# Layer mixing gated delta, latent attention and memory attention branches, with output norm

A Trainium2 kernel in Tile, and a series of changes to it. Each change is traced through the code, then its result is given.

The kernel runs one layer on 512 tokens: a two-direction gated delta branch of eight heads, a latent-attention branch and a memory-attention branch, then gates, branch products and a normalised output projection. Large products split each fp32 operand into a high and a low F32R half and add three TensorE products in PSUM, with weights passing through two-slot tags. In `middle`, `weave` interleaves generator chains (`preps`, `heads_in`, two lanes, `heads_out`) with products popped from `self.fill`, using a modelled clock `now`. TensorE executes in exactly the traced order there, while Tile may reorder ready work on the other engines and places the semaphores. Late loads such as `load_xa` and `load_xe` reuse the slots of tags whose earlier tiles are finished.

## The inputs

The reference program's inputs, by name, type and shape:

~~~text
x_prompt: float32 [1, 256, 1024]
x_sample: float32 [1, 256, 1024]
mem_prompt: float32 [1, 256, 1024]
mem_sample: float32 [1, 256, 1024]
attn_norm_gain: float32 [1, 1024]
w_in: float32 [1, 1024, 9952]
conv_w: float32 [1, 5, 3072]
a_log: float32 [1, 2, 8]
dt_bias: float32 [1, 2, 8]
gdn_norm_gain: float32 [1, 128]
q_norm_gain: float32 [1, 384]
w_q_up: float32 [1, 384, 1536]
kv_norm_gain: float32 [1, 256]
w_kv_up: float32 [1, 256, 2048]
mem_norm_gain: float32 [1, 1024]
w_mem_kv: float32 [1, 1024, 1024]
w_br_gdn: float32 [1, 1024, 1024]
w_br_mla: float32 [1, 1024, 1024]
w_br_mem: float32 [1, 512, 1024]
w_out: float32 [1, 1024, 1024]
final_norm_gain: float32 [1024]
~~~

## The kernel

This version passes the check below. Parts that the changes do not touch are left out, as marked.

~~~python
from contextlib import ExitStack
import numpy as np
import concourse.bass as bass
from concourse import mybir
F32 = mybir.dt.float32
F32R = mybir.dt.float32r
AF = mybir.ActivationFunctionType
ALU = mybir.AluOpType
AX = mybir.AxisListType
P = 128
T = 512
D = 1024
KD = D // P
EPS = 1e-6
NEG = -1e30
O_QKV, O_AB, O_ZG, O_CQ, O_CKV, O_ZM, O_QM, O_ZE, O_G = (
    0, 3072, 3104, 4128, 4512, 4832, 5856, 6368, 6880)
def _chunks(w):
    k, c = w.shape
    return np.ascontiguousarray(
        w.reshape(k // P, P, c // P, P).transpose(2, 1, 0, 3)).reshape(c // P, P, k)
def _pieces(w):
    k, c = w.shape
    return np.ascontiguousarray(
        w.reshape(k // 256, 2, P, c // 512, 512).transpose(3, 0, 2, 1, 4)).reshape(
            c // 512, k // 256, P, 1024)
# ... lines 27 to 56 left out
_CST, _OFF, _SUM = _consts()
def _rope_tables():
    half = 32
    inv = np.float32(10000.0) ** (-np.arange(half, dtype=np.float32) / np.float32(half))
    ang = np.arange(256, dtype=np.float32)[None, :] * inv[:, None].astype(np.float32)
    cos = np.tile(np.cos(ang.astype(np.float64)), (4, 1)).astype(np.float32)
    sin = np.tile(np.sin(ang.astype(np.float64)), (4, 1)).astype(np.float32)
    return np.stack([cos, sin], 1)
# ... lines 65 to 69 left out
    def fm(a):
        return np.ascontiguousarray(a.T.reshape(KD, P, T).transpose(1, 0, 2))
    def tm(a):
        return np.ascontiguousarray(a.reshape(4, P, D).transpose(1, 0, 2))
    def col(a):
        return np.ascontiguousarray(a.reshape(-1, P).T)
# ... lines 76 to 114 left out
C_KM, C_QKV, C_ZG, C_CQ, C_CKV, C_ZM, C_QM, C_ZE, C_G, C_BG, C_BM = (
    0, 4, 28, 36, 39, 41, 49, 53, 57, 81, 89)
def _finish(gen):
    while True:
        try:
            next(gen)
        except StopIteration as e:
            return e.value
class Layer:
    def __init__(self, tc, A):
        self.tc, self.nc, self.A = tc, tc.nc, A
    def pool(self, st, name, space=None, **kw):
        kw.update({"reuse_waits": "tile"} if space is None else {"space": space})
        return st.enter_context(self.tc.tile_pool(name=name, bufs=1, **kw))
    def ps_gm(self, name):
        return self.ps.tile([P, 512], F32, tag="gm", bufs=2, name=name)
    def ps_kk(self, name):
        return self.ps.tile([P, 512], F32, tag="kk", bufs=2, name=name)
    def ps_ms(self, par, name):
        return self.ps.tile([P, 512], F32, tag=f"ms{par}", bufs=2, name=name)
    def ta(self, name):
        return self.pk.tile([P, 512], F32, tag="ta", bufs=2, name=name)
    def tb(self, name):
        return self.pk.tile([P, 512], F32, tag="tb", bufs=2, name=name)
    def ct(self, name):
        return self.pk.tile([P, 512], F32, tag="ct", bufs=2, name=name)
    def s2(self, name, dt=F32):
        return self.pk.tile([P, 512], dt, tag="s2", bufs=5, name=name)
    def c(self, n):
        lo, hi = _OFF[n]
        return self.cst[:, lo:hi]
    def weight(self, src, n, name, pool=None):
        nc = self.nc
        raw = self.p0.tile([P, 1024], F32, tag="wr", bufs=2, name="wr_" + name)
        with self.tc.high_priority(offset=1000):
            d = nc.sync.dma_start(raw[:, :n], src)
        if name in ("vm5", "bg2"):
            self.after = d.ins
        kw = {} if pool else {"tag": "wh", "bufs": 2}
        hi = (pool or self.p0).tile([P, 1024], F32R, name="wh_" + name, **kw)
        nc.scalar.activation(hi[:, :n], raw[:, :n], AF.Copy)
        kw = {} if pool else {"tag": "wl", "bufs": 2}
        lo = (pool or self.p0).tile([P, 1024], F32R, name="wl_" + name, **kw)
        eng = nc.gpsimd if name[0] == "q" or name[:2] in ("g0", "g1") else nc.vector
        eng.tensor_tensor(lo[:, :n], raw[:, :n], hi[:, :n].bitcast(F32), op=ALU.subtract)
        return hi, lo
    def split(self, src, hi, lo, scale=1.0):
        nc = self.nc
        nc.scalar.activation(hi, src, AF.Copy, scale=scale)
        if isinstance(scale, float) and scale == 1.0:
            nc.vector.tensor_tensor(lo, src, hi.bitcast(F32), op=ALU.subtract)
        else:
            nc.vector.scalar_tensor_tensor(lo, src, scale, hi.bitcast(F32), ALU.mult, ALU.subtract)
    def gemm_fm(self, src, nk, xs, name, m=P, ps=None):
        return _finish(self.gemm(src, nk, xs, name, m, ps))
    def gemm(self, src, nk, xs, name, m=P, ps=None):
        nc = self.nc
        hi, lo = self.weight(src, nk * m, name)
        ps = self.ps_gm("gm_" + name) if ps is None else ps
        n = 0
        order = [(p, k) for p in ((hi, 0), (hi, 1), (lo, 0)) for k in range(nk)]
# ... lines 176 to 182 left out
        return ps
    def add_square(self, acc, src, k, eng=0):
        nc = self.nc
        if k == 0:
            nc.scalar.activation(acc, src, AF.Square)
        else:
            sq = self.ct("sq")
            nc.scalar.activation(sq, src, AF.Square)
            (nc.vector if eng else nc.gpsimd).tensor_tensor(acc, acc, sq, op=ALU.add)
    def mean_cols(self, acc, n, name):
        nc = self.nc
        ss = self.ps_kk("ss_" + name)
        for tb in range(4):
            nc.tensor.matmul(ss[:, tb:tb + 1], acc[:, tb * P:(tb + 1) * P], self.c("one"), start=True, stop=True)
        r = self.p0.tile([P, 4], F32, tag="c4", bufs=4, name="ms_" + name)
        nc.vector.tensor_scalar(r, ss[:, 0:4], 1.0 / n, EPS, ALU.mult, ALU.add)
        return r
    def rms_cols(self, acc, name):
        ms = self.mean_cols(acc, D, name)
        r = self.p0.tile([P, 4], F32, name="r_" + name)
        self.nc.gpsimd.tensor_tensor(r, ms, self.c("hf")[:, 0:4], op=ALU.pow)
        return r
    def bcast(self, r, ps):
        for tb in range(4):
            self.nc.tensor.matmul(ps[:, tb * P:(tb + 1) * P], r[:, tb:tb + 1].to_broadcast([P, P]),
                                  self.c("id"), start=True, stop=True)
    def attend(self, h, s, score, scale, vs, op, name):
# ... lines 210 to 216 left out
        mx = self.p0.tile([P, 2], F32, tag="c2", bufs=16, name="mx_" + name)
        nc.vector.tensor_reduce(mx, s3, axis=AX.X, op=ALU.max)
        nb = self.p0.tile([P, 2], F32, tag="c2", bufs=16, name="nb_" + name)
# ... lines 220 to 225 left out
        pt = self.pa.tile([P, 2, 256], F32, tag="pt", bufs=2, name="p_" + name)
        sm = self.p0.tile([P, 2], F32, tag="c2", bufs=16, name="sm_" + name)
# ... lines 228 to 230 left out
        rs = self.p0.tile([P, 2], F32, tag="c2", bufs=16, name="rs_" + name)
# ... lines 232 to 239 left out
        hi = self.pa.tile([P, 512], F32R, tag="ph", bufs=2, name="ph_" + name)
        lo = self.pa.tile([P, 512], F32R, tag="pl", bufs=2, name="pl_" + name)
# ... lines 242 to 248 left out
    def setup(self):
        nc, A = self.nc, self.A
        self.prm = self.p0.tile([P, A["prm"].shape[1]], F32, name="prm")
        pr = self.prm
        self.ag, self.mg = pr[:, 0:8], pr[:, 8:16]
        self.cw = pr[:, 16:136].rearrange("p (f k) -> p f k", k=5)
        self.alog, self.dtb = pr[:, 136:152], pr[:, 152:168]
        self.gg, self.qg, self.kg = pr[:, 168:169], pr[:, 169:172], pr[:, 172:174]
    def mem_v(self):
# ... lines 258 to 261 left out
        for k in range(8):
            hl = self.pk.tile([P, 2, 512], F32R, tag="kq", bufs=8, name=f"mh{k}")
            raw = self.pa.tile([P, 512], F32, tag="K", bufs=8, name=f"memT{k}")
# ... lines 265 to 278 left out
        self.cst = self.p0.tile([P, _CST.shape[1]], F32, name="cst")
# ... lines 280 to 282 left out
        for tb in range(4):
            hi = self.pa.tile([P, 512], F32R, tag="V", bufs=8, name=f"vmh{tb}")
            lo = self.pa.tile([P, 512], F32R, tag="V", bufs=8, name=f"vml{tb}")
# ... lines 286 to 288 left out
    def mem_k(self):
        nc, A, ms = self.nc, self.A, self.mem_xs
        bp = self.ps_kk("rmb")
        self.bcast(self.rm, bp)
        rb = self.s2("rmbs")
        nc.scalar.activation(rb, bp, AF.Copy)
        self.rb = rb
        self.km = []
    def mem_kt(self, h):
            nc, A, ms, rb = self.nc, self.A, self.mem_xs, self.rb
            ps = self.gemm_fm(A["w8"][C_KM + h], 8, ms, f"km{h}")
            kt = self.tb(f"kmt{h}")
            nc.vector.tensor_tensor(kt, ps, rb, op=ALU.mult)
            hi = self.pa.tile([P, 512], F32R, tag="K", bufs=8, name=f"kmh{h}")
            lo = self.pa.tile([P, 512], F32R, tag="K", bufs=8, name=f"kml{h}")
            self.split(kt, hi, lo)
            self.km.append((hi, lo))
    def x_norm(self):
# ... lines 307 to 309 left out
        for k in range(KD):
            hi = self.ph.tile([P, 512], F32R, name=f"hh{k}")
            lo = self.ph.tile([P, 512], F32R, name=f"hl{k}")
            tag, bufs = ("ql", 6) if k < 6 else ("Qn", 4)
            raw = self.pa.tile([P, 512], F32, tag=tag, bufs=bufs, name=f"xT{k}")
# ... lines 315 to 320 left out
    def x_split(self):
        nc = self.nc
        bp = self.ps_kk("rxb")
        self.bcast(self.rx, bp)
        rb = self.s2("rxbs")
        nc.scalar.activation(rb, bp, AF.Copy)
        for k, (hi, lo) in enumerate(self.h):
            raw = self.xT[k]
            (nc.gpsimd if k % 3 == 2 else nc.vector).tensor_tensor(raw, raw, rb, op=ALU.mult)
            self.split(raw, hi, lo, self.ag[:, k:k + 1])
    def mem_q(self, h):
        ps = self.gemm_fm(self.A["w8"][C_QM + h], 8, self.h, f"qm{h}")
        qh = self.pa.tile([P, 512], F32R, tag="Qn", bufs=4, name=f"qmh{h}")
        ql = self.pa.tile([P, 512], F32R, tag="Qn", bufs=4, name=f"qml{h}")
        self.split(ps, qh, ql)
        return qh, ql
# ... lines 337 to 349 left out
    def spill(self, src, dst, name, scale=1.0):
        t = self.ta("sp_" + name)
        self.nc.scalar.activation(t, src, AF.Copy, scale=scale)
        self.nc.scalar.dma_start(dst, t)
    def rotate(self, dst, src, table):
        n = table.shape[0]
        self.nc.vector.tensor_tensor(dst.rearrange("p (s t) -> p s t", s=2), src.rearrange("p (s t) -> p s t", s=2),
                                     table.unsqueeze(1).to_broadcast([n, 2, 256]), op=ALU.mult)
    def rope_key(self):
        nc, A = self.nc, self.A
        ps = self.gemm_fm(A["wkr"], 8, self.h, "kr", m=96)
        cs = self.pa.tile([P, 256], F32, name="cos")
        sn = self.pa.tile([P, 256], F32, name="sin")
# ... lines 363 to 374 left out
        self.ks1 = self.pa.tile([P, 512], F32R, name="ks1")
        self.ks2 = [self.pa.tile([P, 512], F32R, name=f"ks2{i}") for i in range(2)]
# ... lines 377 to 385 left out
        self.ab = self.p0.tile([P, 4, 32], F32, name="ab")
        nc.scalar.activation(self.ab, lp[:, 0:128].rearrange("p (t c) -> p t c", c=32), AF.Copy)
    def decay_a(self):
        nc = self.nc
        l3 = self.ab
        def sm(name):
            return self.p0.tile([P, 4, 16], F32, name=name)
# ... lines 393 to 398 left out
        ea = self.p0.tile([P, 16], F32, name="expa")
# ... lines 400 to 411 left out
    def decay_b(self):
        nc, g = self.nc, self.g
        sm = self.pa.tile([P, 2048], F32, tag="qs1", bufs=1, name="sum")
# ... lines 415 to 420 left out
        self.ngcl = self.p0.tile([P, 2, 4, 8], F32, name="ngcl")
# ... lines 422 to 439 left out
    def q_latent(self):
# ... lines 441 to 443 left out
        for f in range(3):
            ps = self.gemm_fm(A["w8"][C_CQ + f], 8, self.h, f"cq{f}")
            hi = self.pa.tile([P, 512], F32R, tag="ql", bufs=6, name=f"qlh{f}")
            lo = self.pa.tile([P, 512], F32R, tag="ql", bufs=6, name=f"qll{f}")
# ... lines 448 to 451 left out
        self.rq = self.p0.tile([P, 4], F32, name="rq")
        nc.gpsimd.tensor_tensor(self.rq, s4, self.c("hf")[:, 0:4], op=ALU.pow)
        nc.vector.tensor_scalar(self.rq, self.rq, float(192 ** -0.5), None, ALU.mult)
    def kv_latent(self):
# ... lines 456 to 465 left out
        rk = self.p0.tile([P, 4], F32, name="rk")
# ... lines 467 to 470 left out
        for f in range(2):
            nc.vector.tensor_tensor(kv[f], kv[f], bp, op=ALU.mult)
            hi = self.pa.tile([P, 512], F32R, name=f"klh{f}")
            lo = self.pa.tile([P, 512], F32R, name=f"kll{f}")
            self.split(kv[f], hi, lo)
            self.kl.append((hi, lo))
    def mla_rope(self, g):
# ... lines 478 to 480 left out
        qs1 = self.pa.tile([P, 4, 512], F32R, tag="qs1", bufs=1, name=f"qs1{g}")
        qs2 = self.pa.tile([P, 2, 512], F32R, tag="qs2", bufs=1, name=f"qs2{g}")
        for j, (p1, p2, op) in enumerate(((pa, pb, ALU.subtract), (pb, pa, ALU.add))):
# ... lines 484 to 487 left out
            hi = self.pa.tile([P, 512], F32R, tag="Qn", bufs=4, name=f"rh{g}{j}")
            lo = self.pa.tile([P, 512], F32R, tag="Qn", bufs=4, name=f"rl{g}{j}")
# ... lines 490 to 499 left out
    def mla_v(self, g):
# ... lines 501 to 503 left out
        for tb in range(4):
# ... lines 505 to 514 left out
            vh = self.pa.tile([P, 512], F32R, tag="V", bufs=8, name=f"vh{g}{tb}")
            vl = self.pa.tile([P, 512], F32R, tag="V", bufs=8, name=f"vl{g}{tb}")
            self.split(ps, vh, vl)
            vt.append((vh, vl))
    def mla_qk(self, hh, between):
        A = self.A
        r = []
        for w, nk, xs, n, tag, bufs in ((A["w2"], 2, self.kl, "kn", "K", 8), (A["w3"], 3, self.ql, "qn", "Qn", 4)):
            if n == "qn":
                between()
            ps = self.gemm_fm(w[hh], nk, xs, f"{n}{hh}")
            hi = self.pa.tile([P, 512], F32R, tag=tag, bufs=bufs, name=f"{n}h{hh}")
            lo = self.pa.tile([P, 512], F32R, tag=tag, bufs=bufs, name=f"{n}l{hh}")
            self.split(ps, hi, lo)
            r += [hi, lo]
        return r
# ... lines 531 to 561 left out
    def qkv_tile(self, h, part):
        nc, A = self.nc, self.A
        f = (8, 0, 16)[part] + h
        ps = yield from self.gemm(A["w8"][C_QKV + f], 8, self.h, f"qkv{f}")
        if part < 2:
            if part == 0:
                self.kq[h] = self.pk.tile([P, 2, 2, 256], F32, tag="kq", bufs=8, name=f"kq{h}")
            self.conv(ps, f, self.kq[h][:, :, part], f"{f}")
            return
        vf = self.s2(f"vf{h}")
        self.conv(ps, f, vf.rearrange("p (s t) -> p s t", s=2), f"{f}")
        self.vf = vf
    def v_tokens(self, h):
        nc, vf = self.nc, self.vf
        vp = self.ps_ms(0, f"vp{h}")
        for tb in range(4):
            nc.tensor.transpose(vp[:, tb * P:(tb + 1) * P], vf[:, tb * P:(tb + 1) * P], self.c("id"))
            yield 0.11
        vt = self.s2(f"vt{h}")
        nc.scalar.activation(vt, vp, AF.Copy)
        nc.scalar.dma_start(self.d_v[:, h], vt)
        self.v_done.add(h)
    def gdn_prep(self, g, kqs):
# ... lines 585 to 623 left out
        def col(n):
            return self.p0.tile([P, 16], F32, tag=n, bufs=2, name=f"{n}{g}")
# ... lines 626 to 629 left out
        cc = self.p0.tile([P, 2, 16], F32, tag="cc", bufs=2, name=f"cc{g}")
        for d in range(2):
            b = self.b2[:, :, 8 * d + h0:8 * d + h0 + 4].rearrange("p t h -> p h t")
            nc.vector.scalar_tensor_tensor(
                cc[:, d].rearrange("p (h t) -> p h t", h=4), rc.rearrange("p (h t) -> p h t", h=4), 0.5, b,
                ALU.mult, ALU.mult)
        nc.gpsimd.tensor_tensor(nk, k2, c("ph"), op=ALU.pow)
        nc.vector.tensor_scalar(nk, nk, 0.25, None, ALU.mult)
        self.cn[g] = cc, nk
        dd = self.pb.tile([P, 32, 32], F32, tag="blk", bufs=3, name=f"dd{g}")
        for d in range(2):
            t = self.tb(f"nd{g}{d}").rearrange("p (w i) -> p w i", i=32)
            nc.vector.scalar_tensor_tensor(t, eds[d], -1.0, cc[:, d].unsqueeze(2).to_broadcast([P, 16, 32]),
                                           ALU.mult, ALU.mult)
            if d == 0:
# ... lines 645 to 652 left out
        xx = self.pb.tile([P, 32, 32], F32, tag="blk", bufs=3, name=f"xx{g}")
        nc.vector.transpose(out=xx.rearrange("p i j -> p (i j)"), in_=dd.rearrange("p i j -> p (i j)"))
        tt = self.tt
        for i in range(1, 32):
            tm = self.pb.tile([P, 1024], F32, tag="blk", bufs=3, name=f"tm{g}")
            t3 = tm[:, 0:i * i].rearrange("p (a b) -> p a b", a=i)
            (nc.gpsimd if g else nc.vector).tensor_tensor(
                t3, xx[:, i:i + 1, 0:i].to_broadcast([P, i, i]), tt[:, 0:i, 0:i], op=ALU.mult)
            nc.vector.tensor_reduce(tt[:, 0:i, i], t3, axis=AX.X, op=ALU.add)
            if g:
                yield 0.0, 2.0 + 0.005 * i * i
        ts = self.pb.tile([P, 32, 32], F32, tag="blk", bufs=3, name=f"ts{g}")
        (nc.gpsimd if g else nc.vector).tensor_copy(ts, tt.rearrange("p c r -> p r c"))
        if g:
            yield 0.0, 4.0
        o1 = self.pb.tile([P, 32, 32], F32, tag="blk", bufs=3, name=f"o1{g}")
        nc.vector.transpose(out=o1.rearrange("p i j -> p (i j)"), in_=tt.rearrange("p i j -> p (i j)"))
        o2 = self.pb.tile([P, 32, 32], F32, tag="blk", bufs=3, name=f"o2{g}")
        nc.vector.transpose(out=o2.rearrange("p i j -> p (i j)"), in_=ts.rearrange("p i j -> p (i j)"))
        if g:
            yield 0.0, 4.0
        t32 = pg.tile([P, 16, 32], F32, tag="t32", bufs=2, name=f"t32{g}")
        y64 = pg.tile([P, 32, 64], F32, tag="y64", bufs=2, name=f"y64{g}")
        for a in range(4):
            r = slice(32 * a, 32 * a + 32)
            d = a % 2
            nc.vector.tensor_copy(t32[r], (o2 if d else o1)[r, :, 16 * d:16 * d + 16].rearrange("p i u -> p u i"))
            if g:
                yield 0.0, 1.5
        for d in range(2):
            u = slice(16 * d, 16 * d + 16)
            ysrc = o1 if d else o2
            for hf in range(2):
                nc.scalar.activation(y64[:, u, 32 * hf:32 * hf + 32], ysrc[:, :, u].rearrange("p i u -> p u i"),
                                     AF.Copy, scale=c("hm")[:, hf:hf + 1])
                if g:
                    yield 0.0, 2.5
        self.ready[g] = self.now + (10 if g else 74)
        return t32, y64, cc
    def decay_mats(self, hh):
        nc, pg = self.nc, self.pg
        r4 = self.d_r.rearrange("(d h c a) (s i) -> d h c a s i", d=2, h=8, c=2, s=2)
        es = []
        for d in range(2):
            e = pg.tile([P, 2, 384], F32, tag="e", bufs=6, name=f"e{hh}{d}")
            for s in range(2):
                src = r4[d, hh, d, :, s]
                nc.sync.dma_start(e[:, s, 0:256], src.unsqueeze(1).to_broadcast([4, 32, 256]))
                src = r4[d, hh, 1 - d, :, s, 128 * (1 - d):128 * (1 - d) + 128]
                nc.sync.dma_start(e[:, s, 256:384], src.unsqueeze(1).to_broadcast([4, 32, 128]))
            o = 128 if d else 0
            sg = -1 if d else 1
            for r in (slice(o, o + 128), slice(256, 384)):
                nc.gpsimd.affine_select(out=e[:, :, r], in_=e[:, :, r], pattern=[[0, 2], [sg, 128]],
                                        compare_op=ALU.is_ge, fill=NEG, base=0, channel_multiplier=-sg)
            for s in range(2):
                for cp in range(2):
                    cch = cp if d == 0 else 1 - cp
                    r = slice(0, 256) if cp == 0 else slice(256, 384)
                    nc.scalar.activation(e[:, s, r], e[:, s, r], AF.Exp,
                                         bias=self.ngcl[:, d, 2 * s + cch, hh:hh + 1])
            es.append(e)
        return es
    def gdn_in(self, hh):
        nc, pg = self.nc, self.pg
        cc, nk = self.cn[hh // 4]
        h = hh % 4
        kq = self.kq[hh]
        es = self.decay_mats(hh)
        vt = self.s2(f"vs{hh}")
        nc.sync.dma_start(vt, self.d_v[:, hh])
        v3 = vt.rearrange("p (t d) -> p t d", t=4)
        na = pg.tile([P, 2, 2, 384], F32, tag="na", bufs=3, name=f"na{hh}")
        hl = []
        for s in range(2):
            src = kq[:, s].rearrange("p a t -> p (a t)")
            hi = pg.tile([P, 512], F32R, tag="kh", bufs=2, name=f"kh{hh}{s}")
            nc.scalar.activation(hi, src, AF.Copy)
            lo = pg.tile([P, 512], F32R, tag="kl", bufs=2, name=f"kl{hh}{s}")
            nc.gpsimd.tensor_tensor(lo, src, hi.bitcast(F32), op=ALU.subtract)
            hl.append((hi, lo))
        yield 0.0, 6.0
        for s in range(2):
            pc = []
            hi, lo = hl[s]
            for cch in range(2):
                k = slice(cch * P, (cch + 1) * P)
                ps = self.ps_kk(f"kk{hh}{s}{cch}")
                for i, (a, b) in enumerate(((hi, hi), (hi, lo), (lo, hi))):
                    nc.tensor.matmul(ps, a[:, k], b, start=i == 0, stop=i == 2)
                pc.append(ps.rearrange("p (a t) -> p a t", a=2))
                yield 0.70, 6.0 * cch
            for a in range(2):
                for d in range(2):
                    for cp in range(2):
                        cch = cp if d == 0 else 1 - cp
                        w = 4 * h + 2 * s + cch
                        r = slice(256, 384) if cp else slice(0, 256)
                        kin = pc[cch][:, a] if cp == 0 else pc[cch][:, a, 128 * (1 - d):128 * (2 - d)]
                        out = es[d] if a else na[:, d]
                        nc.vector.scalar_tensor_tensor(out[:, s, r], es[d][:, s, r], cc[:, d, w:w + 1], kin,
                                                       ALU.mult, ALU.mult)
        nc.gpsimd.tensor_tensor(v3, v3, nk[:, 4 * h:4 * h + 4].unsqueeze(2).to_broadcast([P, 4, P]), op=ALU.mult)
        self.hd[hh] = na, es, vt
        yield 0.0, 3.0
    def gdn_solve(self, hh):
# ... lines 759 to 762 left out
        v4 = vt.rearrange("p (s c d) -> p s c d", s=2, c=2)
        def ncol(d, s, cch):
            cp = cch if d == 0 else 1 - cch
            return (256 if cp else (128 if d else 0))
        p1 = self.ps_ms(par, f"p1{hh}")
        for j in range(4):
            s, cch = j // 2, j % 2
            for m in range(2):
                for d in range(2):
                    f, sb = (2 * m + 1, 2 * m) if d else (2 * m, 2 * m + 1)
                    n0 = ncol(d, s, cch) + 32 * sb
                    nc.tensor.matmul(p1[32 * sb:32 * sb + 32, 32 * j:32 * j + 32],
                                     na[32 * f:32 * f + 32, d, s, n0:n0 + 32],
                                     t32[32 * f:32 * f + 32, 4 * h + j], start=True, stop=True)
        p1s = pg.tile([P, 128], F32, tag="p1", bufs=2, name=f"p1s{hh}")
        nc.scalar.activation(p1s, p1[:, 0:128], AF.Copy, scale=-1.0)
        yield 0.32, 5.0
        yp = self.ps_ms(par, f"yp{hh}")
        for j in range(4):
            for m in range(2):
                for d in range(2):
                    f, sb = (2 * m + 1, 2 * m) if d else (2 * m, 2 * m + 1)
                    nc.tensor.matmul(yp[32 * f:32 * f + 32, 32 * j:32 * j + 32],
                                     p1s[32 * sb:32 * sb + 32, 32 * j:32 * j + 32],
                                     y64[32 * sb:32 * sb + 32, 16 * d + 4 * h + j, 32 * (1 - d):32 * (1 - d) + 32],
                                     start=True, stop=True)
        for d in range(2):
            for m in range(2):
                f = 2 * m + 1 if d else 2 * m
                r = slice(32 * f, 32 * f + 32)
                dst = y64[r, 16 * d + 4 * h:16 * d + 4 * h + 4, 32 * (1 - d):32 * (1 - d) + 32]
                src = yp[r, 0:128].rearrange("p (j i) -> p j i", j=4)
                nc.scalar.activation(dst, src, AF.Copy)
        yield 0.32, 5.5
        ub = pg.tile([P, 2, 2, 2, P], F32, tag="ub", bufs=2, name=f"ub{hh}")
        self.ub_tiles += 1
        def half(d, first):
            return slice(64, 128) if (d == 1) == first else slice(0, 64)
        for cp in range(2):
            def vin(d, r):
                return v4[r, :, d if cp == 0 else 1 - d]
            if cp == 1:
                xp = self.ps_ms(par, f"x{hh}")
                x4 = xp.rearrange("p (d s e) -> p d s e", d=2, s=2)
                for d in range(2):
                    for s in range(2):
                        o = 0 if d else 128
                        nc.tensor.matmul(x4[:, d, s], na[:, d, s, o:o + 128], ub[:, d, s, 0],
                                         start=True, stop=True)
                for d in range(2):
                    nc.vector.tensor_tensor(v4[:, :, 1 - d], v4[:, :, 1 - d], x4[:, d], op=ALU.subtract)
                yield 0.9, 5.0
            up = self.ps_ms(par, f"u{hh}{cp}")
            u3 = up[:, 0:256].rearrange("p (s e) -> p s e", s=2)
            for s in range(2):
                for d in range(2):
                    r = half(d, True)
                    cch = cp if d == 0 else 1 - cp
                    nc.tensor.matmul(u3[r, s], y64[r, 16 * d + 4 * h + 2 * s + cch], vin(d, r)[:, s],
                                     start=True, stop=True)
            for d in range(2):
                r = half(d, True)
# ... lines 825 to 834 left out
            w2 = pg.tile([P, 2, P], F32, tag=f"w2{par}", bufs=1, name=f"w2{hh}{cp}")
# ... lines 836 to 841 left out
            for s in range(2):
                for d in range(2):
                    sb = half(d, False)
                    cch = cp if d == 0 else 1 - cp
                    nc.tensor.matmul(u3[sb, s], y64[sb, 16 * d + 4 * h + 2 * s + cch], w2[sb, s],
                                     start=True, stop=True)
            for d in range(2):
                sb = half(d, False)
                nc.scalar.activation(ub[sb, d, :, cp], u3[sb], AF.Copy)
            yield 0.58, 5.0
        self.ub[hh] = ub
    def gdn_out(self, hh):
        nc, pg, c = self.nc, self.pg, self.c
        par, kq = hh % 2, self.kq[hh]
        (na, es, vt), ub = self.hd[hh], self.ub[hh]
        op = self.ps_ms(par, f"o{hh}")
        o3 = op.rearrange("p (s t) -> p s t", s=2)
        for s in range(2):
            n = 0
            for d in range(2):
                for cp in range(2):
                    if cp == 0:
                        out, rhs = o3[:, s], es[d][:, s, 0:256]
                    else:
                        lo = 128 * (1 - d)
                        out, rhs = o3[:, s, lo:lo + 128], es[d][:, s, 256:384]
                    nc.tensor.matmul(out, ub[:, d, s, cp], rhs, start=n == 0, stop=n == 3)
                    n += 1
            yield 1.3, 0.0
        self.out = hh + 1
        og = self.ta(f"og{hh}")
        nc.sync.dma_start(og, self.d_z[:, hh])
        nc.vector.scalar_tensor_tensor(og, op, self.gg, og, ALU.mult, ALU.mult)
        sq = self.tb(f"sq{hh}")
        nc.scalar.activation(sq, op, AF.Square)
        nc.scalar.activation(kq[:, :, 1], kq[:, :, 1], AF.Square, scale=0.064)
        s3 = sq.rearrange("p (s t) -> p s t", s=2)
        nc.vector.tensor_tensor(s3, s3, kq[:, :, 1], op=ALU.add)
        yield 0.0, 9
        ssp = self.ps_ms(par, f"so{hh}")
        for tb in range(4):
            nc.tensor.matmul(ssp[:, tb:tb + 1], sq[:, tb * P:(tb + 1) * P], c("one"), start=True, stop=True)
        rr = self.p0.tile([P, 4], F32, tag="c4", bufs=4, name=f"ro{hh}")
        nc.vector.tensor_scalar(rr, ssp[:, 0:4], 1.0 / 128, 128 * EPS * EPS, ALU.mult, ALU.add)
        nc.gpsimd.tensor_tensor(rr, rr, c("hf")[:, 0:4], op=ALU.pow)
        if hh < 6:
            rt = self.tb(f"rt{hh}")
            nc.sync.dma_start(self.d_ro[hh].rearrange("(t p) -> p t", p=P), rr)
            nc.sync.dma_start(rt, self.d_ro[hh:hh + 1].to_broadcast([P, 512]))
            nc.gpsimd.tensor_tensor(og, og, rt, op=ALU.mult)
        else:
            yield 0.9, 6.0
            bp = self.ps_ms(par, f"rob{hh}")
            self.bcast(rr, bp)
            nc.vector.tensor_tensor(og, og, bp, op=ALU.mult)
        hl = self.pk.tile([P, 2, 512], F32R, tag="kq", bufs=8, name=f"xg{hh}")
        self.split(og, hl[:, 0], hl[:, 1], 0.5)
        self.xg[hh] = hl[:, 0], hl[:, 1]
    def silu2(self, dst, ps):
        self.nc.scalar.activation(dst, ps, AF.Tanh, scale=0.5)
        self.nc.vector.scalar_tensor_tensor(dst, dst, 1.0, ps, ALU.add, ALU.mult)
    def mla_gate(self, h):
        z = self.ta(f"za{h}")
        self.silu2(z, self.gemm_fm(self.A["w8"][C_ZM + h], 8, self.h, f"za{h}"))
        return z
    def z_tile(self, chunk, dst, o=None):
        nc = self.nc
        name = f"z{chunk}"
        ps = yield from self.gemm(self.A["w8"][chunk], 8, self.h, name)
        th = self.ct("zt_" + name)
        self.silu2(th, ps)
        if o is not None:
            t = self.ta("zo_" + name)
            nc.sync.dma_start(t, o)
            nc.gpsimd.tensor_tensor(th, th, t, op=ALU.mult)
        nc.sync.dma_start(dst, th)
    def gate(self, j, d):
        name = f"g{j}{d}"
        ps = yield from self.gemm(self.A["w8"][C_G + 8 * j + d], 8, self.h, name)
        th = self.ct("gt_" + name)
        self.nc.scalar.activation(th, ps, AF.Tanh, scale=0.5)
        return th
    def gate_tile(self, j, d):
        th = yield from self.gate(j, d)
        self.nc.scalar.dma_start(self.d_g[j, d], th)
    def operand(self, hl, src):
        raw = hl[:, 1].bitcast(F32)
        self.nc.sync.dma_start(raw, src)
        self.split(raw, hl[:, 0], hl[:, 1], 0.5)
        return hl[:, 0], hl[:, 1]
    def xt(self, name):
        return self.px.tile([P, 2, 512], F32R, tag="x", bufs=8, name=name)
    def branch_mem(self, d):
        nc = self.nc
        gt = yield from self.gate(2, d)
        ps = yield from self.gemm(self.A["w4"][d], 4, self.xe, f"be{d}")
        nc.vector.scalar_tensor_tensor(gt, gt, 1.0, ps, ALU.add, ALU.mult)
        nc.sync.dma_start(self.d_m[d], gt)
    def gate_in(self, j, d):
        nc = self.nc
        gt = self.ct(f"lg_{j}{d}")
        nc.sync.dma_start(gt, self.d_g[j, d])
        if j:
            if d % 2 == 0:
                t, n = ("blk", 3) if d < 6 else ("tt", 1)
                self.mt = self.pb.tile([P, 2, 512], F32, tag=t, bufs=n, name=f"mg{d}")
            self.merged[d] = self.mt[:, d % 2]
            nc.sync.dma_start(self.merged[d], self.d_m[d])
        return gt
    def gated(self, d, gt, ps):
        nc = self.nc
        nc.vector.scalar_tensor_tensor(gt, gt, 1.0, ps, ALU.add, ALU.mult)
        nc.gpsimd.tensor_tensor(self.merged[d], self.merged[d], gt, op=ALU.add)
    def branch(self, j, d, xs, w, name):
        gt = self.gate_in(j, d)
        ps = yield from self.gemm(w[d], 8, xs, f"{name}{d}")
        self.gated(d, gt, ps)
    def output(self):
# ... lines 960 to 965 left out
        fg = self.pe.tile([P, D], F32, name="fg")
# ... lines 967 to 969 left out
        for tb in range(4):
            y = self.pe.tile([P, D], F32, name=f"y{tb}")
# ... lines 972 to 974 left out
            ss.append(self.pe.tile([P, 2], F32, name=f"yss{tb}"))
        def product(ps, hi, lo, j, tb):
            t = slice(tb * P, (tb + 1) * P)
            n = 0
            for q in range(2):
                for a, b in ((0, hi), (1, hi), (0, lo)):
                    nc.tensor.matmul(ps, xs[2 * j + q][a][:, t], b[:, q * 512:(q + 1) * 512],
                                     start=j == 0 and n == 0, stop=j == 3 and n == 5)
                    n += 1
        def add(ps, tb, half):
            y = ys[tb][:, half * 512:(half + 1) * 512]
            nc.vector.tensor_tensor(y, y, ps, op=ALU.add)
            nc.scalar.activation(self.ct("jk"), y, AF.Square, accum_out=ss[tb][:, half:half + 1])
            return y
# ... lines 989 to 993 left out
        for tb in range(4):
            y = add(pss[tb], tb, 0)
            nc.vector.tensor_scalar(ss[tb][:, 0:1], ss[tb][:, 0:1], 1.0 / D, EPS, ALU.mult, ALU.add)
            nc.gpsimd.tensor_tensor(y, y, fg[:, 0:512], op=ALU.mult)
        ws = [self.weight(A["wo"][1, j], 1024, f"wo1{j}", self.pe) for j in range(4)]
        for tb in range(4):
# ... lines 1000 to 1003 left out
            r = self.pe.tile([P, 1], F32, tag="fr", bufs=4, name=f"fr{tb}")
            nc.vector.tensor_scalar(r, ss[tb][:, 1:2], 1.0 / D, ss[tb][:, 0:1], ALU.mult, ALU.add)
            nc.gpsimd.tensor_tensor(r, r, self.c("hf")[:, 0:1], op=ALU.pow)
            out = (A["yp"] if tb < 2 else A["ys"])[0, (tb % 2) * P:(tb % 2 + 1) * P]
            nc.scalar.activation(ys[tb][:, 0:512], ys[tb][:, 0:512], AF.Copy, scale=r)
            nc.scalar.dma_start(out[:, 0:512], ys[tb][:, 0:512])
            nc.vector.scalar_tensor_tensor(y, y, r, fg[:, 512:1024], ALU.mult, ALU.mult)
            nc.sync.dma_start(out[:, 512:1024], y)
    def run(self):
        nc = self.nc
        with ExitStack() as st:
            self.ps = self.pool(st, "ps", bass.MemoryType.PSUM)
            dp = self.pool(st, "dr", bass.MemoryType.DRAM)
            self.d_v = dp.tile([P, 8, 512], F32, name="d_v")
            self.d_r = dp.tile([P, 512], F32, name="d_r")
            self.d_om = dp.tile([P, 4, 512], F32, name="d_om")
            self.d_ro = dp.tile([8, 512], F32, name="d_ro")
            self.d_z = dp.tile([P, 8, 512], F32, name="d_z")
            self.d_xm = dp.tile([P, 4, 512], F32, name="d_xm")
            self.d_xa = dp.tile([P, 8, 512], F32, name="d_xa")
            self.d_m = dp.tile([8, P, 512], F32, name="d_m")
            self.d_g = dp.tile([2, 8, P, 512], F32, name="d_g")
# ... lines 1026 to 1042 left out
    def plan(self):
        self.kq, self.xg, self.merged = {}, {}, [None] * 8
        self.v_done = set()
        self.fill = []
        def qv(h):
            return [(self.qkv_tile, h, 1), (self.qkv_tile, h, 2)]
        k = [(self.qkv_tile, h, 0) for h in range(8)]
        vt = [(self.v_tokens, h) for h in range(8)]
        self.fill += k[0:1] + qv(0) + k[1:2] + vt[0:1] + qv(1) + k[2:3] + vt[1:2] + k[3:4] + qv(2) + k[4:5] + vt[2:3]
        self.fill += qv(3) + k[5:6] + vt[3:4] + k[6:]
        self.xe, self.xa, A = [], [], self.A
        g = [(self.gate_tile, j, d) for j in (0, 1) for d in range(8)]
        z = [(self.z_tile, C_ZG + h, self.d_z[:, h]) for h in range(8)]
        ze = [(self.z_tile, C_ZE + h, self.d_xm[:, h], self.d_om[:, h]) for h in range(4)]
        ze = [(self.z_tile, C_ZE + h, self.d_xm[:, h], self.d_om[:, h]) for h in range(4)]
        be = [(self.branch_mem, d) for d in range(8)]
        xe = [(self.load_xe, f) for f in range(4)]
        self.fill += g[0:14] + z[0:1] + qv(4) + z[1:2] + g[14:15] + vt[4:5] + qv(5) + z[2:3] + g[15:] + vt[5:6] + qv(6) + z[3:4]
        self.fill += ze[0:1] + vt[6:7] + qv(7) + ze[1:3] + vt[7:] + ze[3:] + z[4:6] + xe + z[6:]
        self.fill += be[0:7] + [(self.load_xa,)] + be[7:]
        self.fill += [(self.branch, 1, d, self.xa, A["w8"][C_BM:], "bm") for d in range(8)]
    def fills(self, n):
        while n and self.fill:
            f, *a = self.fill.pop(0)
            _finish(f(*a))
            n -= f != self.v_tokens
    def front(self):
# ... lines 1070 to 1094 left out
        for g in range(2):
# ... lines 1096 to 1098 left out
            for h in range(4):
                fills(1)
                cur, z = nxt, []
                def gate():
                    z.append(self.mla_gate(4 * g + h))
                if h < 3:
                    nxt = self.mla_qk(4 * g + h + 1, gate)
# ... lines 1106 to 1112 left out
    def middle(self):
        nc = self.nc
        fills = self.fills
        self.tt = self.pb.tile([P, 32, 32], F32, tag="tt", bufs=1, name="tt")
        nc.vector.memset(self.tt, 0.0)
        nc.vector.memset(self.tt.rearrange("p a b -> p (a b)")[:, 0:1024:33], 1.0)
        self.hd, self.ub, self.cn, self.out, self.ub_tiles = {}, {}, {}, 0, 0
        self.now, self.ready, self.pr = 0.0, {}, [None, None]
        with self.tc.manual_schedule(engines={mybir.EngineType.PE}):
            self.weave((self.preps(), 1000), (self.heads_in(), 1500), (self.lane(0), 2000), (self.lane(1), 2000),
                       (self.heads_out(), 2000))
    def preps(self):
        for g in range(2):
            yield 0.0, 30.0 * g
            self.pr[g] = yield from self.gdn_prep(g, [self.kq[4 * g + h] for h in range(4)])
    def heads_in(self):
        for h in range(8):
            while h // 4 not in self.cn or h > self.out + 2 or h not in self.v_done:
                yield 0.0, 1.0
            yield from self.gdn_in(h)
    def lane(self, j):
        for h in range(j, 8, 2):
            while h not in self.hd or self.now < self.ready.get(h // 4, 1e9):
                yield 0.0, 1.0
            yield from self.gdn_solve(h)
    def heads_out(self):
        for h in range(8):
            while h not in self.ub:
                yield 0.0, 1.0
            yield from self.gdn_out(h)
    def weave(self, *chains):
        def products():
            while self.fill:
                f, *a = self.fill.pop(0)
                yield from f(*a)
        fill = products()
        at, offset = {c: 0.0 for c, _ in chains}, dict(chains)
        while at:
            c = min(at, key=at.get)
            if at[c] > self.now:
                cost = next(fill, None)
                self.now = at[c] if cost is None else self.now + cost
                continue
            with self.tc.high_priority(offset=offset[c]):
                r = next(c, None)
            if r is None:
                del at[c]
            else:
                self.now += r[0]
                at[c] = self.now + r[1]
        for _ in fill:
            pass
    def back(self):
        self.sth.close()
        self.px = self.pool(self.stx, "px", side="right")
        xg = [self.xg[h] for h in range(8)]
        for d in range(8):
            _finish(self.branch(0, d, xg, self.A["w8"][C_BG:], "bg"))
        self.output()
    def load_xe(self, f):
        t, n = ("blk", 3) if f < 3 else ("tt", 1)
        t = self.pb.tile([P, 2, 512], F32R, tag=t, bufs=n, name=f"xe{f}")
        self.xe.append(self.operand(t, self.d_xm[:, f]))
        yield 0.0
    def load_xa(self):
        assert self.ub_tiles == 8, (self.now, self.ub_tiles)
        pg = self.pg
        for f in range(0, 4, 2):
            t = pg.tile([P, 2, 2, 512], F32R, tag="y64", bufs=2, name=f"xa{f}")
            self.xa += [self.operand(t[:, k], self.d_xa[:, f + k]) for k in range(2)]
        for f in range(4, 8):
            t, n = ("ub", 2) if f < 6 else ("na", 3)
            t = pg.tile([P, 2, 512], F32R, tag=t, bufs=n, name=f"xa{f}")
            self.xa.append(self.operand(t, self.d_xa[:, f]))
        yield 0.0
_INS = ["x_prompt", "x_sample", "mem_prompt", "mem_sample", "attn_norm_gain", "w_in", "conv_w", "a_log",
        "dt_bias", "gdn_norm_gain", "q_norm_gain", "w_q_up", "kv_norm_gain", "w_kv_up", "mem_norm_gain",
        "w_mem_kv", "w_br_gdn", "w_br_mla", "w_br_mem", "w_out", "final_norm_gain"]
def kernel(**inputs):
# ... lines 1192 to 1196 left out
    A = {}
    for k, a in arrays.items():
        A[k[3:-5]] = nc.dram_tensor(k, a.shape, mybir.dt.from_np(a.dtype), kind="ExternalInput").ap()
    for i, n in enumerate(("yp", "ys")):
        A[n] = nc.dram_tensor(f"out_{i}_dram", (1, 256, D), F32, kind="ExternalOutput").ap()
    with _tile.TileContext(nc, schedule_with_timeline_sim=True) as tc:
        Layer(tc, A).run()
    r = _run(nc, [arrays], core_ids=[0])
    return tuple(r.results[0][f"out_{i}_dram"] for i in range(2))
~~~

## The check

Each version is built for the chip and then run in the instruction-level simulator with its race detector on. The run must end, and the outputs must be finite and agree with the reference within bounds. A version can fail by a data race (a PSUM bank conflict among them), a semaphore race, a deadlock, NaN or inf, wrong values, a read of memory that it has not written, or a refusal by the build. The simulator fills memory that was never written with NaN and refuses most reads of bytes that still belong to an earlier tile. Tile gives a tile its slot at its first write; tiles of one tag take their slots in the order in which the code first writes them, while other ready work may be reordered; a deadlock over slots is found when the kernel is built.

## Change 1, to the kernel above

~~~diff
--- before.py
+++ after.py
@@ -155,7 +155,7 @@
         nc.scalar.activation(hi[:, :n], raw[:, :n], AF.Copy)
         kw = {} if pool else {"tag": "wl", "bufs": 2}
         lo = (pool or self.p0).tile([P, 1024], F32R, name="wl_" + name, **kw)
-        eng = nc.gpsimd if name[0] == "q" or name[:2] in ("g0", "g1") else nc.vector
+        eng = nc.gpsimd if name[0] == "q" else nc.vector
         eng.tensor_tensor(lo[:, :n], raw[:, :n], hi[:, :n].bitcast(F32), op=ALU.subtract)
         return hi, lo
     def split(self, src, hi, lo, scale=1.0):
@@ -656,13 +656,13 @@
         for i in range(1, 32):
             tm = self.pb.tile([P, 1024], F32, tag="blk", bufs=3, name=f"tm{g}")
             t3 = tm[:, 0:i * i].rearrange("p (a b) -> p a b", a=i)
-            (nc.gpsimd if g else nc.vector).tensor_tensor(
+            nc.vector.tensor_tensor(
                 t3, xx[:, i:i + 1, 0:i].to_broadcast([P, i, i]), tt[:, 0:i, 0:i], op=ALU.mult)
             nc.vector.tensor_reduce(tt[:, 0:i, i], t3, axis=AX.X, op=ALU.add)
             if g:
                 yield 0.0, 2.0 + 0.005 * i * i
         ts = self.pb.tile([P, 32, 32], F32, tag="blk", bufs=3, name=f"ts{g}")
-        (nc.gpsimd if g else nc.vector).tensor_copy(ts, tt.rearrange("p c r -> p r c"))
+        nc.vector.tensor_copy(ts, tt.rearrange("p c r -> p r c"))
         if g:
             yield 0.0, 4.0
         o1 = self.pb.tile([P, 32, 32], F32, tag="blk", bufs=3, name=f"o1{g}")
@@ -689,7 +689,7 @@
                     yield 0.0, 2.5
         self.ready[g] = self.now + (10 if g else 74)
         return t32, y64, cc
-    def decay_mats(self, hh):
+    def decay_in(self, hh):
         nc, pg = self.nc, self.pg
         r4 = self.d_r.rearrange("(d h c a) (s i) -> d h c a s i", d=2, h=8, c=2, s=2)
         es = []
@@ -700,6 +700,13 @@
                 nc.sync.dma_start(e[:, s, 0:256], src.unsqueeze(1).to_broadcast([4, 32, 256]))
                 src = r4[d, hh, 1 - d, :, s, 128 * (1 - d):128 * (1 - d) + 128]
                 nc.sync.dma_start(e[:, s, 256:384], src.unsqueeze(1).to_broadcast([4, 32, 128]))
+            es.append(e)
+        vt = self.s2(f"vs{hh}")
+        nc.sync.dma_start(vt, self.d_v[:, hh])
+        return es, vt
+    def decay_mats(self, hh, es):
+        nc = self.nc
+        for d, e in enumerate(es):
             o = 128 if d else 0
             sg = -1 if d else 1
             for r in (slice(o, o + 128), slice(256, 384)):
@@ -711,16 +718,14 @@
                     r = slice(0, 256) if cp == 0 else slice(256, 384)
                     nc.scalar.activation(e[:, s, r], e[:, s, r], AF.Exp,
                                          bias=self.ngcl[:, d, 2 * s + cch, hh:hh + 1])
-            es.append(e)
-        return es
     def gdn_in(self, hh):
         nc, pg = self.nc, self.pg
         cc, nk = self.cn[hh // 4]
         h = hh % 4
         kq = self.kq[hh]
-        es = self.decay_mats(hh)
-        vt = self.s2(f"vs{hh}")
-        nc.sync.dma_start(vt, self.d_v[:, hh])
+        es, vt = self.decay_in(hh)
+        yield 0.0, 10.0
+        self.decay_mats(hh, es)
         v3 = vt.rearrange("p (t d) -> p t d", t=4)
         na = pg.tile([P, 2, 2, 384], F32, tag="na", bufs=3, name=f"na{hh}")
         hl = []
@@ -795,7 +800,6 @@
                 nc.scalar.activation(dst, src, AF.Copy)
         yield 0.32, 5.5
         ub = pg.tile([P, 2, 2, 2, P], F32, tag="ub", bufs=2, name=f"ub{hh}")
-        self.ub_tiles += 1
         def half(d, first):
             return slice(64, 128) if (d == 1) == first else slice(0, 64)
         for cp in range(2):
@@ -868,9 +872,9 @@
                     nc.tensor.matmul(out, ub[:, d, s, cp], rhs, start=n == 0, stop=n == 3)
                     n += 1
             yield 1.3, 0.0
-        self.out = hh + 1
         og = self.ta(f"og{hh}")
         nc.sync.dma_start(og, self.d_z[:, hh])
+        self.out = hh + 1
         nc.vector.scalar_tensor_tensor(og, op, self.gg, og, ALU.mult, ALU.mult)
         sq = self.tb(f"sq{hh}")
         nc.scalar.activation(sq, op, AF.Square)
@@ -1059,7 +1063,7 @@
         xe = [(self.load_xe, f) for f in range(4)]
         self.fill += g[0:14] + z[0:1] + qv(4) + z[1:2] + g[14:15] + vt[4:5] + qv(5) + z[2:3] + g[15:] + vt[5:6] + qv(6) + z[3:4]
         self.fill += ze[0:1] + vt[6:7] + qv(7) + ze[1:3] + vt[7:] + ze[3:] + z[4:6] + xe + z[6:]
-        self.fill += be[0:7] + [(self.load_xa,)] + be[7:]
+        self.fill += [(self.load_xa,)] + be
         self.fill += [(self.branch, 1, d, self.xa, A["w8"][C_BM:], "bm") for d in range(8)]
     def fills(self, n):
         while n and self.fill:
@@ -1116,7 +1120,7 @@
         self.tt = self.pb.tile([P, 32, 32], F32, tag="tt", bufs=1, name="tt")
         nc.vector.memset(self.tt, 0.0)
         nc.vector.memset(self.tt.rearrange("p a b -> p (a b)")[:, 0:1024:33], 1.0)
-        self.hd, self.ub, self.cn, self.out, self.ub_tiles = {}, {}, {}, 0, 0
+        self.hd, self.ub, self.cn, self.out, self.idle = {}, {}, {}, 0, 0.0
         self.now, self.ready, self.pr = 0.0, {}, [None, None]
         with self.tc.manual_schedule(engines={mybir.EngineType.PE}):
             self.weave((self.preps(), 1000), (self.heads_in(), 1500), (self.lane(0), 2000), (self.lane(1), 2000),
@@ -1140,10 +1144,16 @@
             while h not in self.ub:
                 yield 0.0, 1.0
             yield from self.gdn_out(h)
+    def can(self, f):
+        return {self.load_xa: self.out == 8, self.branch: len(self.xa) == 8}.get(f, True)
     def weave(self, *chains):
         def products():
             while self.fill:
-                f, *a = self.fill.pop(0)
+                i = next((i for i, (f, *_) in enumerate(self.fill) if self.can(f)), None)
+                if i is None:
+                    yield None
+                    continue
+                f, *a = self.fill.pop(i)
                 yield from f(*a)
         fill = products()
         at, offset = {c: 0.0 for c, _ in chains}, dict(chains)
@@ -1151,6 +1161,7 @@
             c = min(at, key=at.get)
             if at[c] > self.now:
                 cost = next(fill, None)
+                self.idle += at[c] - self.now if cost is None else 0
                 self.now = at[c] if cost is None else self.now + cost
                 continue
             with self.tc.high_priority(offset=offset[c]):
@@ -1175,7 +1186,6 @@
         self.xe.append(self.operand(t, self.d_xm[:, f]))
         yield 0.0
     def load_xa(self):
-        assert self.ub_tiles == 8, (self.now, self.ub_tiles)
         pg = self.pg
         for f in range(0, 4, 2):
             t = pg.tile([P, 2, 2, 512], F32R, tag="y64", bufs=2, name=f"xa{f}")
~~~

The change moves some GpSimd work to VectorE, traces the loads of `e` and `vt` before a yield, and lets `products` skip fill entries that `can` refuses. Two things are to be checked: whether the five `s2` slots suffice when `decay_in` writes `vs` before that yield, and whether `load_xa` is traced only after every matmul that reads the `y64`, `ub` and `na` tiles it replaces.

`heads_in` holds `gdn_in(h)` back while `h > self.out + 2 or h not in self.v_done`, so `vs` loads a stored `d_v`. It also means that heads up to h - 3 have left `gdn_solve`, which reads `vs` last. At most three `vs` tiles have readers still to be traced. `v_tokens` traces the write and the store of `vt` in one step, and the list puts each `vt` before the next head's `vf`. Once the `ed` tiles of `gdn_prep` are read, three `vs`, one `vf` and one `vt` make five, so `bufs=5` suffices, and a sixth tile waits only for work already traced.

`can` admits `load_xa` at `self.out == 8`. `heads_out` waits for `self.ub[h]`, set after the last solve matmul, and `self.out = hh + 1` follows the eight matmuls that read `ub`. Every TensorE read of `y64`, `ub` and `na` is therefore traced first, and `xa0` to `xa7` wait for no later matmul. `branch` needs `len(self.xa) == 8`, which comes after `load_xa`. With nothing admitted, `yield None` moves `now` to `at[c]`, and `for _ in fill` drains the rest.

Verdict: it passes the check.

Result: the version passed the check.

## Change 2, on top of change 1

~~~diff
--- before.py
+++ after.py
@@ -155,7 +155,7 @@
         nc.scalar.activation(hi[:, :n], raw[:, :n], AF.Copy)
         kw = {} if pool else {"tag": "wl", "bufs": 2}
         lo = (pool or self.p0).tile([P, 1024], F32R, name="wl_" + name, **kw)
-        eng = nc.gpsimd if name[0] == "q" else nc.vector
+        eng = nc.gpsimd if name[0] == "q" or name[:2] in ("g0", "g1") else nc.vector
         eng.tensor_tensor(lo[:, :n], raw[:, :n], hi[:, :n].bitcast(F32), op=ALU.subtract)
         return hi, lo
     def split(self, src, hi, lo, scale=1.0):
@@ -888,16 +888,11 @@
         rr = self.p0.tile([P, 4], F32, tag="c4", bufs=4, name=f"ro{hh}")
         nc.vector.tensor_scalar(rr, ssp[:, 0:4], 1.0 / 128, 128 * EPS * EPS, ALU.mult, ALU.add)
         nc.gpsimd.tensor_tensor(rr, rr, c("hf")[:, 0:4], op=ALU.pow)
-        if hh < 6:
-            rt = self.tb(f"rt{hh}")
-            nc.sync.dma_start(self.d_ro[hh].rearrange("(t p) -> p t", p=P), rr)
-            nc.sync.dma_start(rt, self.d_ro[hh:hh + 1].to_broadcast([P, 512]))
-            nc.gpsimd.tensor_tensor(og, og, rt, op=ALU.mult)
-        else:
-            yield 0.9, 6.0
-            bp = self.ps_ms(par, f"rob{hh}")
-            self.bcast(rr, bp)
-            nc.vector.tensor_tensor(og, og, bp, op=ALU.mult)
+        yield 0.9, 5.0
+        bp = self.ps_ms(par, f"rob{hh}")
+        self.bcast(rr, bp)
+        yield 0.9, 0.0
+        nc.vector.tensor_tensor(og, og, bp, op=ALU.mult)
         hl = self.pk.tile([P, 2, 512], F32R, tag="kq", bufs=8, name=f"xg{hh}")
         self.split(og, hl[:, 0], hl[:, 1], 0.5)
         self.xg[hh] = hl[:, 0], hl[:, 1]
@@ -1021,7 +1016,6 @@
             self.d_v = dp.tile([P, 8, 512], F32, name="d_v")
             self.d_r = dp.tile([P, 512], F32, name="d_r")
             self.d_om = dp.tile([P, 4, 512], F32, name="d_om")
-            self.d_ro = dp.tile([8, 512], F32, name="d_ro")
             self.d_z = dp.tile([P, 8, 512], F32, name="d_z")
             self.d_xm = dp.tile([P, 4, 512], F32, name="d_xm")
             self.d_xa = dp.tile([P, 8, 512], F32, name="d_xa")
~~~

The change returns the low halves of the `g0` and `g1` weights to GpSimd and sends every head's norm through `bcast`, dropping `d_ro`. Two things are to be checked: whether `bp` holds its `ms{par}` slot safely across the yield before its read, and whether fills that `can` admits at `out == 8` wait on no slot whose release needs TensorE work traced after them.

`self.bcast(rr, bp)` issues four matmuls into `bp`, one 2 KiB bank, and the only reader is `nc.vector.tensor_tensor(og, og, bp, op=ALU.mult)` after `yield 0.9, 0.0`. `manual_schedule` fixes the order of TensorE alone. That reader needs `og` and the four matmuls, all traced before the yield. A lane's matmul traced in between that wants this `ms{par}` slot therefore waits for VectorE, which waits for nothing behind that matmul. Each column of `bp` holds its token's `rr` on all 128 partitions, as the `d_ro` row did.

At `self.out == 8` all eight solves and the output matmuls of head 7 are traced, so `load_xa` gets its `y64`, `ub` and `na` slots from earlier TensorE work. Head 7 still has `ssp` and `bp` to trace; what it holds meanwhile lies in tags `ta`, `tb`, `c4`, `kq` and `ms1`. `load_xa`, `branch_mem` and `branch` use none of these. The eight `be` entries precede every `branch` in the list, so the `xe` tiles are read before `mg` takes `blk` and `tt`.

Verdict: it passes the check.

Result: the version passed the check.

## Change 3, on top of change 2

~~~diff
--- before.py
+++ after.py
@@ -155,7 +155,7 @@
         nc.scalar.activation(hi[:, :n], raw[:, :n], AF.Copy)
         kw = {} if pool else {"tag": "wl", "bufs": 2}
         lo = (pool or self.p0).tile([P, 1024], F32R, name="wl_" + name, **kw)
-        eng = nc.gpsimd if name[0] == "q" or name[:2] in ("g0", "g1") else nc.vector
+        eng = nc.gpsimd if name[0] == "q" else nc.vector
         eng.tensor_tensor(lo[:, :n], raw[:, :n], hi[:, :n].bitcast(F32), op=ALU.subtract)
         return hi, lo
     def split(self, src, hi, lo, scale=1.0):
@@ -1143,11 +1143,7 @@
     def weave(self, *chains):
         def products():
             while self.fill:
-                i = next((i for i, (f, *_) in enumerate(self.fill) if self.can(f)), None)
-                if i is None:
-                    yield None
-                    continue
-                f, *a = self.fill.pop(i)
+                f, *a = self.fill.pop(0)
                 yield from f(*a)
         fill = products()
         at, offset = {c: 0.0 for c, _ in chains}, dict(chains)
~~~

The change moves the low halves of the `g0` and `g1` weights to VectorE and makes `products` pop fill entries strictly in list order. Two things are to be checked: whether `load_xa` is popped only after the heads' last uses of `y64`, `ub` and `na` are traced, and whether the two-slot `wr` and `wl` tags keep turning over in TensorE's fixed order.

In list order `load_xa` follows `ze[3:] + z[4:6] + xe + z[6:]`, five products behind `v_tokens(7)`, and nothing tests `self.out`. `gdn_in(7)` needs 7 in `v_done`; from there head 7 waits 10.0 + 6.0 + 6.0 + 6.0 + 5.0 + 5.5 = 38.5 before it writes `ub7`, since `hd` is set before the last 3.0. Five products are 120 matmuls, 28.0 at the 0.70 that `gdn_in` charges for three. Head 7 also starts late: `gdn_in(6)` takes at least 31.0 from `v_tokens(6)`, while the four products between the two `v_tokens` take 22.4. From `v_tokens(6)` the two heads thus wait 69.5 against 50.4 of products, and the matmuls of earlier heads would have to fill nearly 19 to reverse the order. The base kernel put seven `be` entries, 252 matmuls or 58.8, ahead of `load_xa`; without them `load_xa` is traced before that write.

`xa4` and `xa5` then precede `ub7` for the two `ub` slots and keep them until `bm7`. Every `bm` product also reads `xa2`. With `xa0` in one `y64` slot, `xa2` needs the slot of `y641`, which head 7's second-chunk matmuls release. Those need the `x4` update, and `x4` reads `ub7`: the circle is closed. `xa6` and `xa7` keep two of the three `na` slots in the same way, so an earlier head can already stop in `gdn_in`.

The `wr` and `wl` tags turn over on either engine while TensorE advances, so they only stall afterwards. The build finds a deadlock.

Verdict: it deadlocks.

Result: the version deadlocked.

~~~text
DeadlockException: Deadlock detected!
Tile xa2_6400 (needed by I-6401, InstDMACopy from kernel.py::928) is waiting for a slot of tag 'y64' of pool 'pg' (bufs=2); all of that tag's slots are held by xa0_6393, y641_5575.
Tile og6_7137 (needed by I-7138, InstDMACopy from kernel.py::876) is waiting for a slot of tag 'ta' of pool 'pk' (bufs=2); all of that tag's slots are held by og4_6482, og5_6826.
Tile na6_6379 (needed by I-6532, InstTensorScalarPtr from kernel.py::758) is waiting for a slot of tag 'na' of pool 'pg' (bufs=3); all of that tag's slots are held by na5_6012, xa6_6415, xa7_6419.
Tile kh71_6776 (needed by I-6777, InstActivation from kernel.py::735) is waiting for a slot of tag 'kh' of pool 'pg' (bufs=2); all of that tag's slots are held by kh61_6384, kh70_6772.
[cut]
~~~

## Change 4, on top of change 1

~~~diff
--- before.py
+++ after.py
@@ -704,20 +704,20 @@
         vt = self.s2(f"vs{hh}")
         nc.sync.dma_start(vt, self.d_v[:, hh])
         return es, vt
-    def decay_mats(self, hh, es):
-        nc = self.nc
+    def decay_mask(self, es):
         for d, e in enumerate(es):
             o = 128 if d else 0
             sg = -1 if d else 1
             for r in (slice(o, o + 128), slice(256, 384)):
-                nc.gpsimd.affine_select(out=e[:, :, r], in_=e[:, :, r], pattern=[[0, 2], [sg, 128]],
-                                        compare_op=ALU.is_ge, fill=NEG, base=0, channel_multiplier=-sg)
-            for s in range(2):
-                for cp in range(2):
-                    cch = cp if d == 0 else 1 - cp
-                    r = slice(0, 256) if cp == 0 else slice(256, 384)
-                    nc.scalar.activation(e[:, s, r], e[:, s, r], AF.Exp,
-                                         bias=self.ngcl[:, d, 2 * s + cch, hh:hh + 1])
+                self.nc.gpsimd.affine_select(out=e[:, :, r], in_=e[:, :, r], pattern=[[0, 2], [sg, 128]],
+                                             compare_op=ALU.is_ge, fill=NEG, base=0, channel_multiplier=-sg)
+    def decay_exp(self, hh, d, e):
+        for s in range(2):
+            for cp in range(2):
+                cch = cp if d == 0 else 1 - cp
+                r = slice(0, 256) if cp == 0 else slice(256, 384)
+                self.nc.scalar.activation(e[:, s, r], e[:, s, r], AF.Exp,
+                                          bias=self.ngcl[:, d, 2 * s + cch, hh:hh + 1])
     def gdn_in(self, hh):
         nc, pg = self.nc, self.pg
         cc, nk = self.cn[hh // 4]
@@ -725,7 +725,11 @@
         kq = self.kq[hh]
         es, vt = self.decay_in(hh)
         yield 0.0, 10.0
-        self.decay_mats(hh, es)
+        self.decay_mask(es)
+        yield 0.0, 2.5
+        self.decay_exp(hh, 0, es[0])
+        yield 0.0, 2.0
+        self.decay_exp(hh, 1, es[1])
         v3 = vt.rearrange("p (t d) -> p t d", t=4)
         na = pg.tile([P, 2, 2, 384], F32, tag="na", bufs=3, name=f"na{hh}")
         hl = []
@@ -1123,7 +1127,7 @@
         self.hd, self.ub, self.cn, self.out, self.idle = {}, {}, {}, 0, 0.0
         self.now, self.ready, self.pr = 0.0, {}, [None, None]
         with self.tc.manual_schedule(engines={mybir.EngineType.PE}):
-            self.weave((self.preps(), 1000), (self.heads_in(), 1500), (self.lane(0), 2000), (self.lane(1), 2000),
+            self.weave((self.preps(), 1000), (self.heads_in(), 300), (self.lane(0), 2000), (self.lane(1), 2000),
                        (self.heads_out(), 2000))
     def preps(self):
         for g in range(2):
~~~

The change splits `decay_mats` into `decay_mask` and `decay_exp` with yields between them, and lowers the priority offset of `heads_in` from 1500 to 300. Two things are to be checked: whether each `e` is loaded, masked and exponentiated before `gdn_in` multiplies by it, and whether the `e`, `na` and `s2` slots are released without waiting on TensorE work ordered behind their next users.

`decay_in` loads columns 0:256 and 256:384 of each `e` for both `s`. `decay_mask` rewrites its ranges in place, and `decay_exp` runs four activations that cover all 384 columns, first on `es[0]`, then on `es[1]`. The multiplications by `es[d][:, s, r]` stand after both calls in the same generator. A yield lets other chains trace in between, but this sequence stays, and Tile orders accesses to one tile by it. The offset 300 only ranks ready instructions.

Head h starts when `self.out` is at least h - 2, so the output matmuls of head h - 3, the last readers of its two `e` tiles, are already traced. Heads h - 2, h - 1 and h hold 2 + 2 + 2 of the six `e` slots. The last readers of `na` are matmuls in `gdn_solve`, traced earlier still, so three `na` slots serve three heads. In `s2`, once the `ed` tiles of `gdn_prep` are read, three `vs`, one `vf` and one `vt` fill five slots. Every slot that a new head takes is released by work traced ahead of it.

Verdict: it passes the check.

Result: the version passed the check.

## Change 5, on top of change 4

~~~diff
--- before.py
+++ after.py
@@ -892,16 +892,11 @@
         rr = self.p0.tile([P, 4], F32, tag="c4", bufs=4, name=f"ro{hh}")
         nc.vector.tensor_scalar(rr, ssp[:, 0:4], 1.0 / 128, 128 * EPS * EPS, ALU.mult, ALU.add)
         nc.gpsimd.tensor_tensor(rr, rr, c("hf")[:, 0:4], op=ALU.pow)
-        if hh < 6:
-            rt = self.tb(f"rt{hh}")
-            nc.sync.dma_start(self.d_ro[hh].rearrange("(t p) -> p t", p=P), rr)
-            nc.sync.dma_start(rt, self.d_ro[hh:hh + 1].to_broadcast([P, 512]))
-            nc.gpsimd.tensor_tensor(og, og, rt, op=ALU.mult)
-        else:
-            yield 0.9, 6.0
-            bp = self.ps_ms(par, f"rob{hh}")
-            self.bcast(rr, bp)
-            nc.vector.tensor_tensor(og, og, bp, op=ALU.mult)
+        yield 0.9, 5.0
+        bp = self.ps_ms(par, f"rob{hh}")
+        self.bcast(rr, bp)
+        yield 0.9, 0.0
+        nc.vector.tensor_tensor(og, og, bp, op=ALU.mult)
         hl = self.pk.tile([P, 2, 512], F32R, tag="kq", bufs=8, name=f"xg{hh}")
         self.split(og, hl[:, 0], hl[:, 1], 0.5)
         self.xg[hh] = hl[:, 0], hl[:, 1]
@@ -1025,7 +1020,6 @@
             self.d_v = dp.tile([P, 8, 512], F32, name="d_v")
             self.d_r = dp.tile([P, 512], F32, name="d_r")
             self.d_om = dp.tile([P, 4, 512], F32, name="d_om")
-            self.d_ro = dp.tile([8, 512], F32, name="d_ro")
             self.d_z = dp.tile([P, 8, 512], F32, name="d_z")
             self.d_xm = dp.tile([P, 4, 512], F32, name="d_xm")
             self.d_xa = dp.tile([P, 8, 512], F32, name="d_xa")
@@ -1148,16 +1142,10 @@
             while h not in self.ub:
                 yield 0.0, 1.0
             yield from self.gdn_out(h)
-    def can(self, f):
-        return {self.load_xa: self.out == 8, self.branch: len(self.xa) == 8}.get(f, True)
     def weave(self, *chains):
         def products():
             while self.fill:
-                i = next((i for i, (f, *_) in enumerate(self.fill) if self.can(f)), None)
-                if i is None:
-                    yield None
-                    continue
-                f, *a = self.fill.pop(i)
+                f, *a = self.fill.pop(0)
                 yield from f(*a)
         fill = products()
         at, offset = {c: 0.0 for c, _ in chains}, dict(chains)
~~~

The change sends every head's norm through `bcast` with an added yield, drops `d_ro`, and removes `can` so that `products` pops the fill in list order. Two things are to be checked: whether `bp` gets and keeps its `ms{par}` slot while the lanes trace further tiles of that tag, and whether `load_xa` is reached only after all heads' uses of `y64`, `ub` and `na` are traced.

`self.bcast(rr, bp)` traces four matmuls, and the one reader, `nc.vector.tensor_tensor(og, og, bp, op=ALU.mult)`, follows `yield 0.9, 0.0`. It runs on VectorE, outside `manual_schedule`, and needs only those matmuls and `og`. A lane's later `ms{par}` matmul can wait for it without a circle.

`products` now pops `load_xa` five products after `v_tokens(7)`, whatever `self.out` is. `gdn_in(7)` needs 7 in `v_done`; then head 7 waits 10.0 + 2.5 + 2.0 + 6.0 + 6.0 + 6.0 + 5.0 + 5.5 = 43.0 before it writes `ub7`. Five products are 120 matmuls, 28.0 at the 0.70 `gdn_in` charges for three. A solve, two outputs and two norms of earlier heads add 5.0 + 5.2 + 3.6, in all 41.8. `load_xa` comes first.

So `xa4` and `xa5` take both `ub` slots ahead of `ub7` and hold them until `bm7`. `bm7` reads `xa2`, and `xa2` waits for `y641`, since `xa0` has the other `y64` slot. Head 7's second-chunk matmuls release `y641`, but they need `x4`, which reads `ub7`. Nothing in this circle can move: a deadlock.

Verdict: it deadlocks.

Result: the version deadlocked.

~~~text
DeadlockException: Deadlock detected!
Tile xa2_6294 (needed by I-6295, InstDMACopy from kernel.py::932) is waiting for a slot of tag 'y64' of pool 'pg' (bufs=2); all of that tag's slots are held by xa0_6287, y641_5540.
Tile kh70_6937 (needed by I-6938, InstActivation from kernel.py::739) is waiting for a slot of tag 'kh' of pool 'pg' (bufs=2); all of that tag's slots are held by kh60_6552, kh61_6556.
Tile og6_7259 (needed by I-7260, InstDMACopy from kernel.py::880) is waiting for a slot of tag 'ta' of pool 'pk' (bufs=2); all of that tag's slots are held by og4_6506, og5_6886.
Tile mg0_7213 (needed by I-7214, InstDMACopy from kernel.py::952) is waiting for a slot of tag 'blk' of pool 'pb' (bufs=3); all of that tag's slots are held by xe0_6139, xe1_6143, xe2_6147.
[cut]
~~~
